# A change to a kernel

A Trainium2 kernel in Tile for eight cores. Each change is traced through the code before it is run; then its result is given, and at the end why.

## The inputs

From the reference program:

~~~python
D_MODEL = 1024
BATCH = 1
SEQ = 1024
DEPTH = 1
D_PLE = 256
D_FF = 2816
NH_M = 4
DV_M = D_MODEL // 8
DK_M = DV_M // 2
CHUNK_M = 64
CONV_W = 4
NH_F = 8
DH_F = D_MODEL // 16
Q_BLOCK = 128
D_MIX = NH_M * DV_M + NH_F * DH_F
IN_SIZES = (2 * NH_M * DK_M, NH_M * DV_M, NH_M * DV_M, 2 * NH_M,
            NH_F * DH_F, NH_F * DH_F, NH_F * DH_F, NH_F)
N_IN = sum(IN_SIZES)
EPS = 1e-6
MLSTM_F_BIAS = 3.0
FOX_F_BIAS = 2.0
kernel_name = "hymba_mlstm_fox_macaron"
_drawn_inputs = setup_float32
def setup_float32(seed: int = 0) -> dict:
    key = jax.random.key(0)
    ks = jax.random.split(key, 24)
    f32 = jnp.float32
    def nrm(k, shape, fan_in):
        return jax.random.normal(k, shape, f32) * fan_in ** -0.5
    def gain(k, n):
        return 1.0 + 0.02 * jax.random.normal(k, (DEPTH, n), f32)
    b_gates = jnp.concatenate(
        [0.1 * jax.random.normal(ks[9], (DEPTH, NH_M), f32),
         MLSTM_F_BIAS + 0.1 * jax.random.normal(ks[10], (DEPTH, NH_M), f32)], axis=-1)
    return {
        "x": jax.random.normal(ks[0], (BATCH, SEQ, D_MODEL), f32),
        "p": jax.random.normal(ks[1], (DEPTH, BATCH, SEQ, D_PLE), f32),
        "ffn1_norm": gain(ks[2], D_MODEL),
        "ffn1_w_gate": nrm(ks[3], (DEPTH, D_MODEL, D_FF), D_MODEL),
        "ffn1_w_up": nrm(ks[4], (DEPTH, D_MODEL, D_FF), D_MODEL),
        "ffn1_w_down": nrm(ks[5], (DEPTH, D_FF, D_MODEL), D_FF),
        "mix_norm": gain(ks[6], D_MODEL),
        "w_in": nrm(ks[7], (DEPTH, D_MODEL, N_IN), D_MODEL),
        "conv_qk": nrm(ks[8], (DEPTH, CONV_W, 2 * NH_M * DK_M), CONV_W),
        "b_mlstm_gates": b_gates,
        "b_fox_f": FOX_F_BIAS + 0.1 * jax.random.normal(ks[11], (DEPTH, NH_F), f32),
        "mlstm_out_norm": gain(ks[12], NH_M * DV_M),
        "fox_out_norm": gain(ks[13], NH_F * DH_F),
        "w_out": nrm(ks[14], (DEPTH, D_MIX, D_MODEL), D_MIX),
        "ffn2_norm": gain(ks[15], D_MODEL),
        "ffn2_w_gate": nrm(ks[16], (DEPTH, D_MODEL, D_FF), D_MODEL),
        "ffn2_w_up": nrm(ks[17], (DEPTH, D_MODEL, D_FF), D_MODEL),
        "ffn2_w_down": nrm(ks[18], (DEPTH, D_FF, D_MODEL), D_FF),
        "ple_gate_norm": gain(ks[19], D_MODEL),
        "w_ple_gate": nrm(ks[20], (DEPTH, D_MODEL, D_MODEL), D_MODEL),
        "w_ple_proj": nrm(ks[21], (DEPTH, D_PLE, D_MODEL), D_PLE),
        "ple_proj_norm": gain(ks[22], D_MODEL),
        "final_norm": 1.0 + 0.02 * jax.random.normal(ks[23], (D_MODEL,), f32),
    }
def setup_float32(seed=0):
    import zlib
    import numpy as np
    out = dict(_drawn_inputs(seed))
    spreads = {}
    factors = {'ffn1_norm': 5.541,
     'mix_norm': 2.888,
     'mlstm_out_norm': 58.832,
     'fox_out_norm': 35.842,
     'ffn2_norm': 8.0,
     'ple_gate_norm': 64.0,
     'ple_proj_norm': 60.92,
     'final_norm': 8.47}
    for name, (base, spread) in spreads.items():
        noise = np.random.default_rng([zlib.crc32(name.encode()), seed]).standard_normal(out[name].shape)
        drawn = base * np.exp(spread * noise) if base else spread * noise
        out[name] = __import__('jax').numpy.asarray(drawn.astype(out[name].dtype))
    for name, factor in factors.items():
        out[name] = (out[name] * factor).astype(out[name].dtype)
    return out
def setup_inputs():
    return {k: jnp.asarray(v).astype(jnp.bfloat16) for k, v in setup_float32(0).items()}
~~~

## The kernel

This version passes the check below. Parts that the changes do not touch are left out, as marked.

~~~python
from contextlib import ExitStack
import concourse.bass as bass
from concourse import mybir
from concourse.libnrt import PhysicalAddress, get_dma_mask_from_physical, logical_to_physical_core_id
ACT = mybir.ActivationFunctionType
ALU = mybir.AluOpType
BF = mybir.dt.bfloat16
HF = mybir.dt.float16
F32 = mybir.dt.float32
AX = mybir.AxisListType
CHIP = [list(range(8))]
D = 1024
KT = D // 128
FF = 1408
FT = FF // 128
CHUNKS = ((0, 2), (2, 3), (5, 4), (9, 2))
EPS = 1e-6
NEG = -1.0e30
def input_shard_spec():
    eight = ("core_a", "core_b", "hbm")
    spec = {"fox_out_norm": (None, eight)}
    for f in ("ffn1", "ffn2"):
        spec[f + "_w_gate"] = (None, None, "hbm")
        spec[f + "_w_up"] = (None, None, "hbm")
        spec[f + "_w_down"] = (None, "hbm", None)
    return spec
def kernel(tc, ins, outs):
    nc = tc.nc
    with ExitStack() as ctx:
        ctx.enter_context(nc.allow_non_contiguous_dma(reason="small strided loads"))
        ctx.enter_context(nc.allow_low_precision("16-bit operands of fp32 accumulations"))
        Kernel(tc, nc, ins, outs[0], ctx).run()
class Kernel:
    def __init__(self, tc, nc, ins, out, ctx):
        self.tc, self.nc, self.ins, self.out = tc, nc, ins, out
        pool = lambda name, bufs: ctx.enter_context(tc.sbuf_pool(name=name, bufs=bufs))
        self.cst = pool("cst", 1)
        self.wts = pool("wts", 1)
        self.act = pool("act", 1)
        self.wk = pool("wk", 2)
        self.ps = ctx.enter_context(tc.psum_pool(name="ps", bufs=1))
    def bank(self, name, shape=(128, 512), dt=F32, tag="misc"):
        return self.ps.tile(list(shape), dt, name=name, tag=tag, bufs=2)
    def rstd(self, ssq, n, name, scale=1.0):
        nc = self.nc
        shape = list(ssq.shape)
        r = self.wk.tile(shape, F32, name=name, tag="rstd" + str(shape[1]))
        q = 1.0 / (scale * scale)
        nc.vector.tensor_scalar(out=r[:], in0=ssq, scalar1=q / n, scalar2=q * EPS, op0=ALU.mult, op1=ALU.add)
        nc.gpsimd.tensor_tensor(out=r[:], in0=r[:], in1=self.mhalf[:].broadcast_to(shape), op=ALU.pow)
        return r
    def row_rstd(self, h, name, hold=None):
        nc = self.nc
        if name == "nm1_r":
            sq = self.act.tile([128, D], BF, name=name + "_sq", tag="x1")
        else:
            sq = self.wk.tile([128, D], BF, name=name + "_sq", tag="sq", bufs=1)
        own = "N" if name == "nm1_r" else ""
        ssq = self.wk.tile([128, 2], F32, name=name + "_ssq", tag="ssq" + own)
# ... lines 60 to 62 left out
        r = self.wk.tile([128, 1], F32, name=name, tag="rstd1" + own)
        i = nc.vector.scalar_tensor_tensor(out=r[:], in0=ssq[:, 0:1], scalar=D * EPS, in1=ssq[:, 1:2], op0=ALU.add, op1=ALU.add)
        if hold:
            self.after(i, hold)
        nc.gpsimd.tensor_tensor(out=r[:], in0=r[:], in1=self.mhalf[:], op=ALU.pow)
        return r
    def norm_T(self, h, gT, name, lat=2.0, hold=None, tag="misc"):
        nc = self.nc
        r = self.row_rstd(h, name + "_r", hold)
        dr = self.wk.tile([128, 128], HF, name=name + "_d", tag="diagN" if name == "nm1" else "diag")
        nc.vector.tensor_scalar(out=dr[:], in0=self.ident[:], scalar1=r[:], scalar2=D**0.5, op0=ALU.mult, op1=ALU.mult)
        yield 0.0, lat
        uT = self.act.tile([128, KT, 128], HF, name=name + "_T", tag="uTN" if name == "nm1" else "uT", bufs=1 if name == "nm1" else 2)
        g = gT[:].unsqueeze(2).broadcast_to([128, KT, 128])
        for n in range(2):
            pt = self.bank(name + "p", (128, 4, 128), tag=tag)
            for k in range(4):
                kk = n * 4 + k
                nc.tensor.matmul(pt[:, k, :], h[:, kk * 128 : (kk + 1) * 128], dr[:], start=True, stop=True)
            m = 4 - 2 * n
            self.mark[name] = nc.vector.tensor_tensor(out=uT[:, n * 4 : n * 4 + m, :], in0=pt[:, 0:m, :], in1=g[:, n * 4 : n * 4 + m, :], op=ALU.mult)
            for k in range(m, 4):
                nc.scalar.mul(uT[:, n * 4 + k, :], pt[:, k, :], gT[:, n * 4 + k : n * 4 + k + 1])
        yield 0.6, 0.8
        return uT
    def after(self, later, earlier):
        later, earlier = (getattr(i, "ins", i) for i in (later, earlier))
        info = mybir.DependencyInfo(mybir.DependencyClass.NoSync, mybir.DependencyReason.SCHED_ONLY)
        self.tc.add_manual_dep(later, earlier.name, info, reason="issue order")
    def pair_send(self, dst, src):
        tc = self.tc
        with tc.collective(replica_groups=CHIP, shared_outs=[dst], sems=1, alternate_barrier_sems=True) as cc:
            for arm in tc.SwitchCoreId([mybir.EngineType.Pool], n=128):
                me = int(arm)
                pa = PhysicalAddress.from_phys(me ^ 1)
                mask = get_dma_mask_from_physical(me, me ^ 1)
                cc.remote_dma(dst, src, remote_sem=cc.sems[0], pid=pa.pnc, routing_id=pa.rid, dma_engine_mask=mask)
            cc.wait_inc(cc.sems[0], 16, acquire=[dst], expected_ns=2500)
    def gather(self, cc, sem, every, o):
        for arm in self.tc.SwitchCoreId([mybir.EngineType.Pool], n=128):
            rank = arm.logical % 8
            core = lambda r: logical_to_physical_core_id(arm.logical - rank + r)
            masks = [get_dma_mask_from_physical(core(r), core(0)) for r in range(1, 8)]
            if rank:
                root = PhysicalAddress.from_phys(core(0))
                cc.remote_dma(every[:, rank, :], o[:], remote_sem=sem, pid=root.pnc, routing_id=root.rid, dma_engine_mask=masks[rank - 1])
            else:
                cc.wait_entry_barrier(synchronizes=[])
                cc.wait_inc(sem, sum(m.bit_count() for m in masks), acquire=[every[:]], expected_ns=1500)
    def spread(self, dst, src, **pattern):
        tc = self.tc
        with tc.collective(replica_groups=CHIP, shared_outs=[dst], sems=1) as cc:
            inc = cc.remote_dma_broadcast_einops(dst, src, remote_sem=cc.sems[0], **pattern)
            cc.wait_inc(cc.sems[0], inc, acquire=[dst])
    def constants(self):
        nc = self.nc
        c = self.cst
        self.ident = c.tile([128, 128], HF, name="ident")
        nc.gpsimd.memset(self.ident[:], 1.0)
        nc.gpsimd.affine_select(out=self.ident[:], in_=self.ident[:], pattern=[[-1, 128]], compare_op=ALU.is_equal, fill=0.0, base=0, channel_multiplier=1)
        self.identq = c.tile([128, 128], HF, name="identq")
        nc.vector.tensor_scalar_mul(self.identq[:], self.ident[:], 1.0 / 16)
        self.mhalf = c.tile([128, 1], F32, name="mhalf")
        nc.gpsimd.memset(self.mhalf[:], -0.5)
        self.identb = c.tile([128, 128], BF, name="identb")
        nc.vector.tensor_copy(self.identb[:], self.ident[:])
        self.maskq = c.tile([128, 128], BF, name="maskq")
        nc.gpsimd.memset(self.maskq[:], 0.0)
        nc.gpsimd.affine_select(out=self.maskq[:], in_=self.maskq[:], pattern=[[-1, 128]], compare_op=ALU.is_ge, fill=NEG, base=0, channel_multiplier=1)
        self.maskT = c.tile([128, 4, 128], BF, name="maskT")
        nc.gpsimd.memset(self.maskT[:], 0.0)
        nc.gpsimd.affine_select(out=self.maskT[:], in_=self.maskT[:], pattern=[[0, 4], [1, 128]], compare_op=ALU.is_ge, fill=NEG, base=0, channel_multiplier=-1)
        self.neg8 = c.tile([128, 128], HF, name="neg8")
        nc.gpsimd.memset(self.neg8[:], -8.0)
    def core_constants(self):
        nc, ins, c = self.nc, self.ins, self.cst
        pid_f = c.tile([68, 1], F32, name="pidf")
        pid_h = c.tile([68, 1], F32, name="pidh")
        iota = c.tile([68, 16], F32, name="iota")
        nc.gpsimd.iota(iota[:], [[1, 16]], base=0, channel_multiplier=0, allow_small_or_imprecise_dtypes=True)
        tab = nc.dram_tensor("pid_tab", [68, 16], F32, kind="Internal")
        nc.sync.dma_start(out=tab[:, :], in_=iota[:])
        nc.sync.dma_start(out=pid_f[:], in_=tab[:, bass.ds(self.pid, 1)])
        nc.sync.dma_start(out=pid_h[:], in_=tab[:, bass.ds(self.pid // 2, 1)])
        row = c.tile([68, 1], F32, name="rowi")
        nc.gpsimd.iota(row[:], [[1, 1]], base=0, channel_multiplier=1, allow_small_or_imprecise_dtypes=True)
        self.sel = c.tile([68, 2, 4], HF, name="sel")
        for n, cols in enumerate((((pid_h, 0, 1.0), (pid_h, 32, 1.0), (pid_h, 64, 1.0), (pid_f, 4, -1.0)), ((pid_h, 0, 1.0), (pid_h, 0, -1.0), (pid_h, 0, -1.0), (pid_f, 4, -1.0)))):
            for i, (pidt, base, value) in enumerate(cols):
                t = self.sel[:, n, i : i + 1]
                nc.vector.tensor_scalar(out=t, in0=row[:], scalar1=-float(base), scalar2=pidt[:], op0=ALU.add, op1=ALU.is_equal)
                if value != 1.0:
                    nc.vector.tensor_scalar_mul(t, t, value)
        self.selC = c.tile([68, 128], HF, name="selC")
        nc.vector.tensor_scalar_mul(self.selC[:], self.sel[:, 0, 3:4].broadcast_to([68, 128]), 8.0)
        self.selG = c.tile([68, 2, 128], HF, name="selG")
        for n in range(2):
            nc.vector.tensor_scalar_mul(self.selG[:, n, :], self.sel[:, n, 2:3].broadcast_to([68, 128]), -1.0)
        conv = c.tile([128, 2, 4], BF, name="conv")
        nc.gpsimd.memset(conv[0:64, :, :], 0.0)
        src = ins["conv_qk"][0].rearrange("w c -> c w")
        h64 = (self.pid // 2) * 64
        nc.sync.dma_start(out=conv[64:128, 0, :], in_=src[bass.ds(h64, 64), :])
        nc.sync.dma_start(out=conv[64:128, 1, :], in_=src[bass.ds(h64 + 256, 64), :])
        convf = c.tile([128, 2, 4], F32, name="convf")
        nc.vector.tensor_copy(convf[:], conv[:])
        self.taps = c.tile([128, 2, 4, 128], BF, name="taps")
        nc.gpsimd.memset(self.taps[:], 0.0)
        for a in range(2):
            for j in range(4):
                nc.vector.tensor_scalar_mul(self.taps[64:128, a, j, a * 64 : a * 64 + 64], self.ident[64:128, 64:128], convf[64:128, a, j : j + 1])
        b = c.tile([36, 1], BF, name="gb")
        nc.gpsimd.memset(b[:], 0.0)
        bm, bf = ins["b_mlstm_gates"], ins["b_fox_f"]
        nc.sync.dma_start(out=b[0:4, :], in_=bm[:, 4:8].rearrange("o c -> c o"))
        nc.sync.dma_start(out=b[4:12, :], in_=bf[:, :].rearrange("o c -> c o"))
        nc.sync.dma_start(out=b[32:36, :], in_=bm[:, 0:4].rearrange("o c -> c o"))
        self.gbias = c.tile([36, 1], F32, name="gbias")
        nc.vector.tensor_copy(self.gbias[:], b[:])
        self.gm = c.tile([128, 512], BF, name="gm")
        self.gf = c.tile([128, 64], BF, name="gf")
    def gain(self, src, tag):
        g = self.cst.tile([128, D], BF, name="g_" + tag, tag="g_" + tag)
        self.nc.sync.dma_start(out=g[:], in_=src.partition_broadcast(128))
        return g
    def gain_T(self, name):
        b = self.cst.tile([128, KT], BF, name="gTb_" + name)
        self.nc.sync.dma_start(out=b[:], in_=self.ins[name][0].rearrange("(k p) -> p k", p=128))
        g = self.cst.tile([128, KT], F32, name="gT_" + name)
        self.nc.gpsimd.tensor_copy(g[:], b[:])
        return g
    def load(self, tag, src, shape, after=None):
        t = self.wts.tile(list(shape), BF, name=tag, tag=tag)
        n = -(-shape[1] * shape[2] // 2048)
        step = shape[1] // n
        for o in range(0, shape[1], step):
            e = min(o + step, shape[1])
            self.paced(self.nc.sync.dma_start(out=t[:, o:e, :], in_=src[:, o:e, :]), after)
        return t
    def paced(self, inst, after=None):
        inst = getattr(inst, "ins", inst)
        dep = mybir.DependencyInfo(mybir.DependencyClass.Sync, mybir.DependencyReason.DATA)
        if self.pace and len(self.bulk) >= 2:
            self.tc.add_manual_dep(inst, self.bulk[-2].name, dep, reason="paced load")
        if after is not None:
            self.tc.add_manual_dep(inst, getattr(after, "ins", after).name, dep, reason="load after exchange")
        self.bulk.append(inst)
    def ffn_load(self, f, after=(None,) * 4, extra=None):
        ins = self.ins
        wg, wu, wd = ins[f + "_w_gate"][0], ins[f + "_w_up"][0], ins[f + "_w_down"][0]
        w = {}
        for c, (j0, nj) in enumerate(CHUNKS):
            o, n = j0 * 128, nj * 128
            for nm, src in (("g", wg), ("u", wu)):
                w[nm, c] = self.load(f"w{nm}{c}", src[:, o : o + n].rearrange("(k p) c -> p k c", p=128), (128, KT, n), after[c])
            w["d", c] = self.load(f"wd{c}", wd[o : o + n, :].rearrange("(j p) c -> p j c", p=128), (128, nj, D), after[c])
            if c == 0 and extra:
                extra()
        return w
    def win_load(self):
        nc = self.nc
        src = self.ins["w_in"][0]
        rows = lambda ap: ap.rearrange("(k p) c -> p k c", p=128)
        h = self.hbm
        self.wgate = self.wts.tile([128, KT, 36], BF, name="wgate")
        nc.gpsimd.memset(self.wgate[:], 0.0)
        for o, n, at in ((1540, 4, 0), (3080, 8, 4), (1536, 4, 32)):
            nc.sync.dma_start(out=self.wgate[:, :, at : at + n], in_=rows(src[:, o : o + n]))
# ... lines 231 to 238 left out
        nc.sync.dma_start(out=self.gf[:], in_=self.ins["fox_out_norm"][0].partition_broadcast(128))
    def halves(self, nm, tags, after=None):
        src = self.ins[nm][0]
        return [self.load(tags[n], src[:, n * 512 : (n + 1) * 512].rearrange("(k p) c -> p k c", p=128), (128, KT, 512), after) for n in range(2)]
    def ffn(self, f, w, uT, hold=()):
        nc = self.nc
        pd = [self.ps.tile([128, 512], F32, name=f"{f}pd{n}", tag=f"pd{n}", bufs=1) for n in range(2)]
        def chunk(j):
            c = next(i for i, (o, n) in enumerate(CHUNKS) if o <= j < o + n)
            return c, j - CHUNKS[c][0]
        def down(j, act):
            c, jj = chunk(j)
            for n in range(2):
                nc.tensor.matmul(pd[n][:], act[:], w["d", c][:, jj, n * 512 : (n + 1) * 512], start=(j == 0), stop=(j == FT - 1))
        prev = []
        for j in range(FT):
            c, jj = chunk(j)
            pg = self.bank(f"{f}pg", (128, 2, 128), tag="pg")
            for half, nm in enumerate("gu"):
                for k in range(KT):
                    nc.tensor.matmul(pg[:, half, :], w[nm, c][:, k, jj * 128 : (jj + 1) * 128], uT[:, k, :], start=(k == 0), stop=(k == KT - 1))
            if len(prev) == 2:
                down(*prev.pop(0))
            t = self.wk.tile([128, 128], F32, name=f"{f}t", tag="fft")
            nc.scalar.activation(t[:], pg[:, 0, :], ACT.Tanh, scale=0.5)
            s = self.wk.tile([128, 128], F32, name=f"{f}s", tag="ffs", bufs=1)
            i = nc.vector.scalar_tensor_tensor(out=s[:], in0=t[:], scalar=1.0, in1=pg[:, 0, :], op0=ALU.add, op1=ALU.mult)
            for first, mark in hold:
                if j >= first:
                    self.after(i, self.mark[mark])
            a = self.wk.tile([128, 128], HF, name=f"{f}a", tag="ffa", bufs=3)
            nc.vector.scalar_tensor_tensor(out=a[:], in0=s[:], scalar=1.0 / 32, in1=pg[:, 1, :], op0=ALU.mult, op1=ALU.mult)
            prev.append((j, a))
            yield 1.6, 0.0, 1
        for p in prev:
            down(*p)
        return pd
    def ffn_reduce(self, f, pd, h_in, h):
        nc = self.nc
        send = self.act.tile([128, D], HF, name=f + "send", tag="send")
        recv = self.act.tile([128, D], HF, name=f + "recv", tag="recv")
        nc.vector.tensor_scalar_mul(send[:, 0:512], pd[0][:], 8.0)
        nc.scalar.mul(send[:, 512:1024], pd[1][:], 8.0)
        self.pair_send(recv[:], send[:])
        for n in range(2):
            sl = slice(n * 512, (n + 1) * 512)
            nc.vector.scalar_tensor_tensor(out=h[:, sl], in0=pd[n][:], scalar=8.0, in1=h_in[:, sl], op0=ALU.mult, op1=ALU.add)
        yield 0.4, 3.5
        for n in range(2):
            sl = slice(n * 512, (n + 1) * 512)
            self.mark[f] = nc.vector.tensor_tensor(out=h[:, sl], in0=h[:, sl], in1=recv[:, sl], op=ALU.add)
    def project(self, ph, uT, tag):
# ... lines 291 to 294 left out
        ab = a.tile([12, 128], F32, name="ab", tag="abka")
        gl = a.tile([36, 128], F32, name="gl")
        nc.vector.tensor_scalar(out=gl[:], in0=pgt[:], scalar1=self.gbias[:], scalar2=None, op0=ALU.add)
        send = a.tile([128, 8, 192], HF, name="zsend", tag="zsend")
        recv = a.tile([128, 8, 192], HF, name="zrecv", tag=f"zrecv{ph}")
# ... lines 300 to 303 left out
        dst = send[0:64, :, 0:128].rearrange("p (t two) c -> p t two c", two=2)
# ... lines 305 to 313 left out
        dst = send[64:128, :, 0:128].rearrange("p (t hh two) c -> p t hh two c", t=2, two=2)
# ... lines 315 to 322 left out
        gp = a.tile([68, 2, 128], HF, name="gp")
        nc.vector.tensor_copy(gp[:, 0, :], gr[:])
        nc.vector.tensor_tensor(out=gp[:, 1, :], in0=gr[:], in1=gp[:, 0, :], op=ALU.subtract)
        gall = a.tile([68, 8, 2, 128], HF, name="gall", tag="gall")
# ... lines 327 to 330 left out
        src = pn[:].rearrange("p (s c) -> p s c", s=8)
        sent = nc.scalar.copy(send[:, :, 128:192], src)
        with self.tc.collective(replica_groups=CHIP, shared_outs=[gall[:], recv[:]], sems=1) as cc:
            inc = cc.remote_dma_broadcast_einops(gall[:].rearrange("p s a c -> p s (a c)"), gp[:].rearrange("p a c -> p (a c)"), remote_sem=cc.sems[0], repeat="R p c -> S p R c")
            inc += cc.remote_dma_broadcast_einops(recv[:], send[:], remote_sem=cc.sems[0], rearrange="R p S c -> S p R c")
            cc.wait_inc(cc.sems[0], inc, acquire=[gall[:], recv[:]])
        yield 1.8, 0.0
        po = self.bank("pzo", tag=tag)
        for k in range(KT):
            nc.tensor.matmul(po[:], uT[:, k, :], self.win["o"][:, k, :], start=(k == 0), stop=(k == KT - 1))
        t = self.wk.tile([128, 512], F32, name="to", tag="w512")
        i = nc.scalar.activation(t[:], po[:], ACT.Tanh, scale=0.5)
        self.after(i, sent)
        go = a.tile([128, 512], HF, name="go", tag=f"go{ph}")
# ... lines 345 to 350 left out
    def gates(self, ph, gall):
# ... lines 352 to 354 left out
        ends = a.tile([68, 4], F32, name="ends")
        nc.vector.tensor_tensor(out=ends[:], in0=g[:, :, 0, 127], in1=g[:, :, 1, 127], op=ALU.add)
        O = self.O
        nc.vector.tensor_tensor_scan(O[:, b0 + 1 : b0 + 5], ends[:], self.zer[0:68, :], O[:, b0 : b0 + 1], ALU.add, ALU.add)
        oh = a.tile([68, 2, 4], HF, name="oh")
        nc.vector.tensor_copy(oh[:, 0, :], O[:, b0 : b0 + 4])
        self.mark["oh", ph] = nc.vector.tensor_tensor(out=oh[:, 1, :], in0=O[:, b0 : b0 + 4], in1=oh[:, 0, :], op=ALU.subtract)
        def select(out, pairs):
            for i, (l, r) in enumerate(pairs):
                nc.tensor.matmul(out, l, r, start=(i == 0), stop=(i == len(pairs) - 1))
# ... lines 365 to 376 left out
        E = a.tile([128, 4, 128], F32, name="E", tag="E")
# ... lines 378 to 384 left out
        cb = a.tile([128, 512], F32, name="cb", tag=f"cb{ph}")
# ... lines 386 to 391 left out
    def conv(self, ph, recv):
# ... lines 393 to 407 left out
        th = self.wk.tile([128, 512], F32, name="th", tag="w512")
        pf = pcv[:].rearrange("p j c -> p (j c)")
        nc.scalar.activation(th[:], pf, ACT.Tanh, scale=0.5)
        qm = a.tile([64, 512], BF, name="qm")
        km = a.tile([64, 512], BF, name="km")
# ... lines 413 to 418 left out
    def mlstm(self, ph, recv, qm, km, E, sendY):
        nc, a = self.nc, self.act
        b0 = ph * 4
        F, W, G = (self.col[:, b0 : b0 + 4, i] for i in range(3))
        negR = self.negR
        ex = a.tile([128, 4, 4], F32, name="ex")
# ... lines 425 to 430 left out
        va = a.tile([128, 4, 65], HF, name="va")
# ... lines 432 to 437 left out
        ka = a.tile([128, 4, 64], BF, name="ka", tag="abka")
# ... lines 439 to 443 left out
        PT = a.tile([128, 512], BF, name="PT")
# ... lines 445 to 465 left out
        num = a.tile([128, 4, 65], F32, name="num")
# ... lines 467 to 471 left out
        den = a.tile([128, 4], F32, name="den")
# ... lines 473 to 475 left out
        h = a.tile([128, 4, 64], F32, name="hm", tag="hm")
        nc.vector.tensor_tensor(out=h[:], in0=num[:, :, 0:64], in1=den[:].unsqueeze(2).broadcast_to([128, 4, 64]), op=ALU.mult)
        sq = a.tile([128, 4, 64], HF, name="hsq", tag="hsq")
        nc.vector.scalar_tensor_tensor(out=sq[:], in0=h[:], scalar=1.0 / 128, in1=h[:], op0=ALU.mult, op1=ALU.mult)
        ssq = a.tile([128, 4, 1], F32, name="hssq")
        nc.vector.tensor_reduce(ssq[:, :, 0], sq[:], AX.X, ALU.add)
        two = lambda ap, c: ap.unsqueeze(2).broadcast_to([128, 4, 2, c])
# ... lines 483 to 487 left out
    def fox(self, ph, recv, sendY):
# ... lines 489 to 493 left out
        mp = a.tile([128, 4, 2], F32, name="mp")
        dg = a.tile([128, 4, 128], HF, name="dg")
        for i in range(4):
            for part in range(ph + 1):
                nb = i + 1 if part == ph else 4
                S = self.bank("S", tag="s1")
# ... lines 500 to 504 left out
                junk = self.wk.tile([128, 512], BF, name="junk", tag="junk", bufs=1)
# ... lines 506 to 516 left out
        P = a.tile([128, 3328], HF, name="P", tag="P")
        for j in range(n_all):
            i0 = max(0, j - b0)
            w = (4 - i0) * 128
            S = self.bank("ST", tag="s1")
# ... lines 522 to 535 left out
        rs = a.tile([128, 4], F32, name="rs")
        nc.vector.reciprocal(rs[:], po[:, :, 64])
        o = a.tile([128, 4, 64], F32, name="of", tag="hm")
        nc.vector.tensor_tensor(out=o[:], in0=po[:, :, 0:64], in1=rs[:].unsqueeze(2).broadcast_to([128, 4, 64]), op=ALU.mult)
        sq = a.tile([128, 4, 64], HF, name="osq", tag="hsq")
        nc.vector.scalar_tensor_tensor(out=sq[:], in0=o[:], scalar=1.0 / 64, in1=o[:], op0=ALU.mult, op1=ALU.mult)
        ssq = a.tile([128, 4], F32, name="ossq")
# ... lines 543 to 545 left out
        sy = sendY[0][:].rearrange("p (j two) c -> p j two c", two=2)
        two = lambda ap: ap.unsqueeze(2).broadcast_to([128, 4, 2, 64])
        nc.vector.tensor_tensor(out=sy[:, :, :, 0:64], in0=two(o[:]), in1=r[:].unsqueeze(2).unsqueeze(3).broadcast_to([128, 4, 2, 64]), op=ALU.mult)
        yield (1.4 if ph else 0.7), 0.0
    def mix_out(self, ph, sendY, go, h):
        nc, a = self.nc, self.act
        yf = a.tile([128, 8, 64], HF, name="recvF")
        rm = a.tile([128, 8, 68], HF, name="recvM")
        tc = self.tc
        with tc.collective(replica_groups=CHIP, shared_outs=[yf[:], rm[:]], sems=1) as cc:
            inc = sum(cc.remote_dma_broadcast_einops(d[:], s[:], remote_sem=cc.sems[0], rearrange="R p S c -> S p R c") for d, s in ((yf, sendY[0]), (rm, sendY[1])))
            cc.wait_inc(cc.sems[0], inc, acquire=[yf[:], rm[:]])
        yield 0.0, 3.5
        ssq = a.tile([128, 4], F32, name="yssq")
        nc.vector.tensor_reduce(ssq[:], rm[:, :, 64:66].rearrange("p (h two) o -> p h two o", two=2), AX.XY, ALU.add)
        ym = a.tile([128, 4, 128], HF, name="ym")
        self.mark["ym", ph] = nc.vector.tensor_tensor(out=ym[:].rearrange("p h (two c) -> p (h two) c", two=2), in0=rm[:, :, 0:64], in1=go[:].rearrange("p (s c) -> p s c", s=8), op=ALU.mult)
        r = self.rstd(ssq[:], 1, "yr")
        self.mark["ymr", ph] = nc.vector.tensor_tensor(out=ym[:], in0=ym[:], in1=r[:].unsqueeze(2).broadcast_to([128, 4, 128]), op=ALU.mult)
        yield 0.0, 1.5
        yT = a.tile([128, KT, 128], HF, name="yT")
        for n in (1, 0):
            pt = self.bank("yTp", (128, 4, 128), HF)
            for k in range(4):
                nc.tensor.transpose(pt[:, k, :], yf[:, 2 * k : 2 * k + 2, :] if n else ym[:, k, :], self.ident[:])
            if n:
                nc.scalar.copy(yT[:, 4:8, :], pt[:])
            else:
                self.mark["yT", ph] = nc.vector.tensor_copy(yT[:, 0:4, :], pt[:])
        yield 0.6, 0.6
        for n in range(2):
            pw = self.bank("pw")
            for k in (4, 5, 6, 7, 0, 1, 2, 3):
                self.mark["pw", ph] = nc.tensor.matmul(pw[:], yT[:, k, :], self.wout[n][:, k, :], start=(k == 4), stop=(k == 3))
            sl = slice(n * 512, (n + 1) * 512)
            nc.vector.tensor_tensor(out=h[:, sl], in0=pw[:], in1=h[:, sl], op=ALU.add)
        yield 3.5, 0.5
    def ple(self, ph, g, wp, pr):
        nc, a = self.nc, self.act
        pt = self.bank("ppT", (128, 2, 128), BF)
        for k in range(2):
            nc.tensor.transpose(pt[:, k, :], pr[:, k * 128 : (k + 1) * 128], self.identb[:])
        pT = self.wk.tile([128, 2, 128], BF, name="pT_sb", tag="pT", bufs=1)
        nc.vector.tensor_copy(pT[:], pt[:])
        pleh = a.tile([128, D], HF, name="pleh", tag=f"x{ph}")
        sq = self.wk.tile([128, D], BF, name="plesq", tag="sq", bufs=1)
        ssq = a.tile([128, 2], F32, name="plessq")
        for n in range(2):
            sl = slice(n * 512, (n + 1) * 512)
            pp = self.bank("pple")
            for k in range(2):
                nc.tensor.matmul(pp[:], pT[:, k, :], wp[:, k, sl], start=(k == 0), stop=(k == 1))
            nc.scalar.activation(sq[:, sl], pp[:], ACT.Square, accum_out=ssq[:, n : n + 1])
            nc.vector.tensor_tensor(out=pleh[:, sl], in0=pp[:], in1=g[:, sl], op=ALU.mult)
        s1 = a.tile([128, 1], F32, name="ples1")
        nc.vector.tensor_tensor(out=s1[:], in0=ssq[:, 0:1], in1=ssq[:, 1:2], op=ALU.add)
        r = self.rstd(s1[:], D, "pler", 0.5)
        nc.vector.tensor_scalar_mul(pleh[:], pleh[:], r[:])
        yield 1.0, 0.0
        return pleh
    def gate_norm(self, ph, h, gg):
        nc, a = self.nc, self.act
        r = self.row_rstd(h, f"n3{ph}_r")
        nc.vector.tensor_scalar_mul(r[:], r[:], 256.0)
        uT = a.tile([128, KT, 128], HF, name=f"n3{ph}_T", tag="uT", bufs=2)
        g = gg[:].unsqueeze(2).broadcast_to([128, KT, 128])
        for n in range(2):
            pt = self.bank(f"n3{ph}p", (128, 4, 128))
            for k in range(4):
                kk = n * 4 + k
                nc.tensor.matmul(pt[:, k, :], h[:, kk * 128 : (kk + 1) * 128], self.identq[:], start=True, stop=True)
            m = 4 - 2 * n
            nc.vector.tensor_tensor(out=uT[:, n * 4 : n * 4 + m, :], in0=pt[:, 0:m, :], in1=g[:, n * 4 : n * 4 + m, :], op=ALU.mult)
            for k in range(m, 4):
                nc.scalar.mul(uT[:, n * 4 + k, :], pt[:, k, :], gg[:, n * 4 + k : n * 4 + k + 1])
        yield 0.6, 0.8
        return uT, r
    def finish(self, ph, h, uT, r, pleh, gfin, tag, cc, every):
        nc = self.nc
        ssq = self.wk.tile([128, 3], F32, name=f"n4{ph}_ssq", tag="ssq3")
        sq = self.wk.tile([128, D], BF, name=f"n4{ph}_sq", tag="sq", bufs=1)
        for i, (o, w) in enumerate(((0, 512), (512, 256), (768, 256))):
            n, c = o // 512, o % 512
            pw = self.bank("pgate", tag=tag)
            for k in range(KT):
                nc.tensor.matmul(pw[:, 0:w], uT[:, k, :], self.wple[n][:, k, c : c + w], start=(k == 0), stop=(k == KT - 1))
            sl = slice(o, o + w)
            t = self.wk.tile([128, 512], F32, name="tg", tag="w512")
            nc.scalar.activation(t[:, 0:w], pw[:, 0:w], ACT.Tanh, scale=r[:])
            d = nc.vector.scalar_tensor_tensor(out=t[:, 0:w], in0=t[:, 0:w], scalar=1.0, in1=pleh[:, sl], op0=ALU.add, op1=ALU.mult)
            if ph == 0:
                self.after(d, self.mark["ffn21"])
            nc.vector.tensor_tensor(out=h[:, sl], in0=t[:, 0:w], in1=h[:, sl], op=ALU.add)
            nc.scalar.activation(sq[:, sl], h[:, sl], ACT.Square, accum_out=ssq[:, i : i + 1])
            if i == 1:
                nc.vector.scalar_tensor_tensor(out=ssq[:, 0:1], in0=ssq[:, 0:1], scalar=D * EPS, in1=ssq[:, 1:2], op0=ALU.add, op1=ALU.add)
            yield w / 256, 0.0
        rf = self.wk.tile([128, 1], F32, name=f"n4{ph}_r", tag="rstd1")
        nc.vector.tensor_tensor(out=rf[:], in0=ssq[:, 0:1], in1=ssq[:, 2:3], op=ALU.add)
        nc.gpsimd.tensor_tensor(out=rf[:], in0=rf[:], in1=self.mhalf[:], op=ALU.pow)
        o = self.wk.tile([128, 512], BF, name="o", tag=f"o{ph}", bufs=1)
        cols = bass.ds(self.vhbm * 512, 512)
        nc.vector.scalar_tensor_tensor(out=o[:], in0=h[:, cols], scalar=rf[:], in1=gfin[:, cols], op0=ALU.mult, op1=ALU.mult)
        self.gather(cc, cc.sems[ph], every, o)
        dst = self.out[0, ph * 512 : ph * 512 + 512, :].rearrange("(r p) (two c) -> p r two c", p=128, two=2)
        src = every[:].rearrange("p (r two) c -> p r two c", two=2)
        with self.tc.If(self.pid == 0):
            nc.sync.dma_start(out=dst[:, :, 1, :], in_=src[:, :, 1, :])
            nc.sync.dma_start(out=dst[:, 1:4, 0, :], in_=src[:, 1:4, 0, :])
            nc.sync.dma_start(out=dst[:, 0, 0, :], in_=o[:])
        yield 0.0, 0.0
    def run(self):
        nc, ins, a, c = self.nc, self.ins, self.act, self.cst
        self.bulk, self.pace = [], False
        self.mark = {}
        self.pid = nc.sync.partition_id()
        self.hbm = self.pid % 2
        pair = self.pid // 2
        self.vhbm = nc.vector.partition_id() % 2
        x = []
        for ph in range(2):
            x.append(a.tile([128, D], BF, name=f"x{ph}", tag=f"x{ph}"))
        rows = lambda t, ph: t[bass.ds(pair * 128 + ph * 512, 128), :]
        nc.sync.dma_start(out=x[0][:], in_=rows(ins["x"][0], 0))
        self.constants()
        gain_g1 = self.gain_T("ffn1_norm")
        w1 = self.ffn_load("ffn1", extra=lambda: nc.sync.dma_start(out=x[1][:], in_=rows(ins["x"][0], 1)))
        g1, gmix = gain_g1, self.gain_T("mix_norm")
        self.pace = True
        self.win_load()
        g2, gg = (self.gain_T(n) for n in ("ffn2_norm", "ple_gate_norm"))
        self.rows = a.tile([68, 128], F32, name="rows")
        nc.gpsimd.memset(self.rows[:], 0.0)
        self.zer = c.tile([128, 4], F32, name="zer")
        nc.gpsimd.memset(self.zer[:], 0.0)
        self.col = a.tile([128, 8, 4], F32, name="col")
        self.negR = a.tile([128, 9], F32, name="negR")
        nc.gpsimd.memset(self.negR[:, 0:1], 0.0)
        self.O = a.tile([68, 9], F32, name="O")
        nc.gpsimd.memset(self.O[:], 0.0)
        self.C = a.tile([64, 7, 65], F32, name="C")
        self.Cb = a.tile([64, 7, 65], BF, name="Cb")
        self.vf = a.tile([128, 8, 65], HF, name="vf")
        nc.gpsimd.memset(self.vf[:, :, 64:65], 1.0)
        self.cb, self.zrecv = [], []
        h = [a.tile([128, D], HF, name=f"h{ph}", tag=f"h{ph}") for ph in range(2)]
        state = {}
        def ffn1(ph):
            hold = ((4, "ffn10"),) if ph else ()
            pd = yield from self.ffn("ffn1", w1, state["n1", ph], hold)
            yield from self.ffn_reduce(f"ffn1{ph}", pd, x[ph], h[ph])
        def n1(ph):
            state["n1", ph] = yield from self.norm_T(x[ph], g1, f"n1{ph}", hold=self.mark["n10"] if ph else None)
        def z(ph):
            tag = "pg" if ph else "misc"
            uT = yield from self.norm_T(h[ph], gmix, f"nm{ph}", hold=self.mark["dg", 0] if ph else None, tag=tag)
            state["z", ph] = yield from self.project(ph, uT, tag)
            self.zrecv.append(state["z", ph][0])
        def mixer(ph):
            recv, go, gall = state["z", ph]
            sy = a.tile([128, 8, 64], HF, name="sendF", tag=f"sendF{ph}"), a.tile([128, 8, 68], HF, name="sendM", tag=f"sendM{ph}")
            nc.vector.memset(sy[1][:, :, 66:68], 0.0)
            state["y", ph] = sy, go
            qm, km = yield from self.conv(ph, recv)
            E = yield from self.gates(ph, gall)
            state["mix", ph] = qm, km, E
        def heads(ph):
            recv, sy = state["z", ph][0], state["y", ph][0]
            yield self.mlstm(ph, recv, *state["mix", ph], sy)
            yield from self.fox(ph, recv, sy)
        def mix_out(ph):
            yield from self.mix_out(ph, *state["y", ph], h[ph])
        def n2(ph):
            state["n2", ph] = yield from self.norm_T(h[ph], g2, f"n2{ph}", hold=None if ph else self.mark["oh", 1])
        def ple():
            state["pleh"] = []
            for ph in range(2):
                pr = a.tile([128, 256], BF, name="prow", tag=f"prow{ph}")
                nc.sync.dma_start(out=pr[:], in_=rows(ins["p"][0, 0], ph))
                p = yield from self.ple(ph, state["gp"], state["wp"], pr)
                state["pleh"].append(p)
            state["gfin"] = self.gain(ins["final_norm"][:], "a")
            nc.vector.tensor_scalar_mul(state["gfin"][:], state["gfin"][:], D**0.5)
        def ffn2(ph):
            pd = yield from self.ffn("ffn2", state["w2"], state["n2", ph], () if ph else ((0, ("oh", 1)), (6, ("ym", 1))))
            yield from self.ffn_reduce(f"ffn2{ph}", pd, h[ph], h[ph])
        def n3(ph):
            state["n3", ph] = yield from self.gate_norm(ph, h[ph], gg)
        def finish(ph, cc, every):
            yield from self.finish(ph, h[ph], *state["n3", ph], state["pleh"][ph], state["gfin"], "misc" if ph else "s1", cc, every)
        interleave(n1(0))
        interleave(n1(1))
        interleave(ffn1(0))
        interleave(z(0))
        interleave(ffn1(1))
        self.wout = self.halves("w_out", ("wout0", "wout1"))
        state["w2"] = self.ffn_load("ffn2")
        state["gp"] = self.gain(ins["ple_proj_norm"][0], "a")
        interleave(mixer(0))
        interleave(heads(0))
        interleave(mix_out(0))
        interleave(z(1))
        state["wp"] = self.load("win_m", ins["w_ple_proj"][0].rearrange("(k p) c -> p k c", p=128), (128, 2, D))
        self.wple = self.halves("w_ple_gate", ("win_f", "win_v"))
        interleave(mixer(1))
        interleave(n2(0))
        interleave(heads(1))
        interleave(ple())
        interleave(mix_out(1))
        interleave(n2(1))
        interleave(ffn2(0))
        interleave(n3(0))
        interleave(ffn2(1))
        interleave(n3(1))
        every = [self.wts.tile([128, 8, 512], BF, name=f"every{ph}", tag="win_o" if ph else "wout0") for ph in range(2)]
        with self.tc.collective(replica_groups=CHIP, shared_outs=[e[:] for e in every], sems=2, alternate_barrier_sems=True) as cc:
            for ph in range(2):
                interleave(finish(ph, cc, every[ph]))
def interleave(*chains):
    now = 0.0
    live = [[0.0, 0, float(i), c] for i, c in enumerate(chains)]
    while live:
        ready = [e for e in live if e[0] <= now]
        if not ready:
            now = min(e[0] for e in live)
            continue
        e = min(ready, key=lambda e: (e[1], e[2]))
        try:
            step = next(e[3])
        except StopIteration:
            live.remove(e)
            continue
        if not isinstance(step, tuple):
            live.append([now, 0, e[2] - 0.1, step])
            continue
        cost, lat, *rank = step
        now += cost
        e[0], e[1] = now + lat, rank[0] if rank else 0
~~~

## The check

Each version is built for the chip and then run in the instruction-level simulator with its race detector on. The run must end, and the outputs must be finite and agree with the reference within bounds. A version can fail by a data race, a semaphore race, a deadlock, NaN or inf, wrong values, a read of memory that it has not written, or a refusal by the build. The simulator fills memory that was never written with NaN and refuses most reads of bytes that still belong to an earlier tile. Tile gives a tile its slot at its first write; tiles of one tag take their slots in the order in which the code first writes them, while other ready work may be reordered; a deadlock over slots is found when the kernel is built.

## Change 1, to the kernel above

~~~diff
--- before.py
+++ after.py
@@ -105,7 +105,7 @@
             masks = [get_dma_mask_from_physical(core(r), core(0)) for r in range(1, 8)]
             if rank:
                 root = PhysicalAddress.from_phys(core(0))
-                cc.remote_dma(every[:, rank, :], o[:], remote_sem=sem, pid=root.pnc, routing_id=root.rid, dma_engine_mask=masks[rank - 1])
+                cc.remote_dma(every[:, rank - 1, :], o[:], remote_sem=sem, pid=root.pnc, routing_id=root.rid, dma_engine_mask=masks[rank - 1])
             else:
                 cc.wait_entry_barrier(synchronizes=[])
                 cc.wait_inc(sem, sum(m.bit_count() for m in masks), acquire=[every[:]], expected_ns=1500)
@@ -182,8 +182,8 @@
         self.gm = c.tile([128, 512], BF, name="gm")
         self.gf = c.tile([128, 64], BF, name="gf")
     def gain(self, src, tag):
-        g = self.cst.tile([128, D], BF, name="g_" + tag, tag="g_" + tag)
-        self.nc.sync.dma_start(out=g[:], in_=src.partition_broadcast(128))
+        g = self.cst.tile([128, 512], BF, name="g_" + tag, tag="g_" + tag)
+        self.nc.sync.dma_start(out=g[:], in_=src[bass.ds(self.hbm * 512, 512)].partition_broadcast(128))
         return g
     def gain_T(self, name):
         b = self.cst.tile([128, KT], BF, name="gTb_" + name)
@@ -587,16 +587,16 @@
             nc.tensor.transpose(pt[:, k, :], pr[:, k * 128 : (k + 1) * 128], self.identb[:])
         pT = self.wk.tile([128, 2, 128], BF, name="pT_sb", tag="pT", bufs=1)
         nc.vector.tensor_copy(pT[:], pt[:])
-        pleh = a.tile([128, D], HF, name="pleh", tag=f"x{ph}")
+        pleh = a.tile([128, 512], HF, name="pleh", tag=f"x{ph}")
         sq = self.wk.tile([128, D], BF, name="plesq", tag="sq", bufs=1)
         ssq = a.tile([128, 2], F32, name="plessq")
         for n in range(2):
-            sl = slice(n * 512, (n + 1) * 512)
             pp = self.bank("pple")
             for k in range(2):
-                nc.tensor.matmul(pp[:], pT[:, k, :], wp[:, k, sl], start=(k == 0), stop=(k == 1))
-            nc.scalar.activation(sq[:, sl], pp[:], ACT.Square, accum_out=ssq[:, n : n + 1])
-            nc.vector.tensor_tensor(out=pleh[:, sl], in0=pp[:], in1=g[:, sl], op=ALU.mult)
+                nc.tensor.matmul(pp[:], pT[:, k, :], wp[:, n, k, :], start=(k == 0), stop=(k == 1))
+            nc.scalar.activation(sq[:, n * 512 : (n + 1) * 512], pp[:], ACT.Square, accum_out=ssq[:, n : n + 1])
+            if n == 0:
+                nc.vector.tensor_tensor(out=pleh[:], in0=pp[:], in1=g[:], op=ALU.mult)
         s1 = a.tile([128, 1], F32, name="ples1")
         nc.vector.tensor_tensor(out=s1[:], in0=ssq[:, 0:1], in1=ssq[:, 1:2], op=ALU.add)
         r = self.rstd(s1[:], D, "pler", 0.5)
@@ -620,40 +620,47 @@
                 nc.scalar.mul(uT[:, n * 4 + k, :], pt[:, k, :], gg[:, n * 4 + k : n * 4 + k + 1])
         yield 0.6, 0.8
         return uT, r
-    def finish(self, ph, h, uT, r, pleh, gfin, tag, cc, every):
-        nc = self.nc
-        ssq = self.wk.tile([128, 3], F32, name=f"n4{ph}_ssq", tag="ssq3")
+    def finish(self, ph, h, uT, r, pleh, gfin, tag):
+        nc = self.nc
+        hf = self.act.tile([128, 512], HF, name=f"hf{ph}", tag=f"hf{ph}")
+        o = self.act.tile([128, 258], F32, name="o", tag=f"o{ph}")
+        rows, ssq = o[:, 0:256].bitcast(HF), o[:, 256:258]
         sq = self.wk.tile([128, D], BF, name=f"n4{ph}_sq", tag="sq", bufs=1)
-        for i, (o, w) in enumerate(((0, 512), (512, 256), (768, 256))):
-            n, c = o // 512, o % 512
-            pw = self.bank("pgate", tag=tag)
+        for i in range(2):
+            pw = self.bank("pgate", (128, 256), tag=tag)
+            sl = slice(i * 256, i * 256 + 256)
             for k in range(KT):
-                nc.tensor.matmul(pw[:, 0:w], uT[:, k, :], self.wple[n][:, k, c : c + w], start=(k == 0), stop=(k == KT - 1))
-            sl = slice(o, o + w)
+                nc.tensor.matmul(pw[:], uT[:, k, :], self.wple[:, k, sl], start=(k == 0), stop=(k == KT - 1))
             t = self.wk.tile([128, 512], F32, name="tg", tag="w512")
-            nc.scalar.activation(t[:, 0:w], pw[:, 0:w], ACT.Tanh, scale=r[:])
-            d = nc.vector.scalar_tensor_tensor(out=t[:, 0:w], in0=t[:, 0:w], scalar=1.0, in1=pleh[:, sl], op0=ALU.add, op1=ALU.mult)
+            nc.scalar.activation(t[:, 0:256], pw[:], ACT.Tanh, scale=r[:])
+            d = nc.vector.scalar_tensor_tensor(out=t[:, 0:256], in0=t[:, 0:256], scalar=1.0, in1=pleh[:, sl], op0=ALU.add, op1=ALU.mult)
             if ph == 0:
                 self.after(d, self.mark["ffn21"])
-            nc.vector.tensor_tensor(out=h[:, sl], in0=t[:, 0:w], in1=h[:, sl], op=ALU.add)
-            nc.scalar.activation(sq[:, sl], h[:, sl], ACT.Square, accum_out=ssq[:, i : i + 1])
-            if i == 1:
-                nc.vector.scalar_tensor_tensor(out=ssq[:, 0:1], in0=ssq[:, 0:1], scalar=D * EPS, in1=ssq[:, 1:2], op0=ALU.add, op1=ALU.add)
-            yield w / 256, 0.0
-        rf = self.wk.tile([128, 1], F32, name=f"n4{ph}_r", tag="rstd1")
-        nc.vector.tensor_tensor(out=rf[:], in0=ssq[:, 0:1], in1=ssq[:, 2:3], op=ALU.add)
-        nc.gpsimd.tensor_tensor(out=rf[:], in0=rf[:], in1=self.mhalf[:], op=ALU.pow)
-        o = self.wk.tile([128, 512], BF, name="o", tag=f"o{ph}", bufs=1)
-        cols = bass.ds(self.vhbm * 512, 512)
-        nc.vector.scalar_tensor_tensor(out=o[:], in0=h[:, cols], scalar=rf[:], in1=gfin[:, cols], op0=ALU.mult, op1=ALU.mult)
-        self.gather(cc, cc.sems[ph], every, o)
-        dst = self.out[0, ph * 512 : ph * 512 + 512, :].rearrange("(r p) (two c) -> p r two c", p=128, two=2)
-        src = every[:].rearrange("p (r two) c -> p r two c", two=2)
+            nc.vector.tensor_tensor(out=hf[:, sl], in0=t[:, 0:256], in1=h[:, bass.ds(self.vhbm * 512 + i * 256, 256)], op=ALU.add)
+            nc.scalar.activation(sq[:, sl], hf[:, sl], ACT.Square, scale=D**-0.5, accum_out=ssq[:, i : i + 1])
+            nc.vector.tensor_tensor(out=rows[:, sl], in0=hf[:, sl], in1=gfin[:, sl], op=ALU.mult)
+        return o
+    def store(self, ph, o, every):
+        nc = self.nc
+        ssq = self.wk.tile([128, 8, 2], F32, name="fssq", tag="fssq", bufs=1)
+        nc.vector.tensor_copy(ssq[:, 0, :], o[:, 256:258])
+        nc.vector.tensor_copy(ssq[:, 1:8, :], every[:, :, 256:258])
+        r = self.wk.tile([128, 4], F32, name=f"n4{ph}_s", tag="fs")
+        nc.vector.tensor_reduce(r[:], ssq[:].rearrange("p (j two) c -> p j two c", two=2), AX.XY, ALU.add)
+        r = self.rstd(r[:], 1, f"n4{ph}_r")
+        fin = self.wts.tile([128, 4, D], BF, name=f"fin{ph}", tag="wout1" if ph else "win_v")
+        dst = self.out[0, ph * 512 : ph * 512 + 512, :].rearrange("(r p) c -> p r c", p=128)
+        for j in (0, 3, 1, 2):
+            for half in range(2):
+                src = (every[:, 2 * j + half - 1, 0:256] if j + half else o[:, 0:256]).bitcast(HF)
+                to = fin[:, j, half * 512 : half * 512 + 512]
+                if j == 3:
+                    nc.scalar.mul(to, src, r[:, j : j + 1])
+                else:
+                    nc.vector.tensor_scalar_mul(to, src, r[:, j : j + 1])
         with self.tc.If(self.pid == 0):
-            nc.sync.dma_start(out=dst[:, :, 1, :], in_=src[:, :, 1, :])
-            nc.sync.dma_start(out=dst[:, 1:4, 0, :], in_=src[:, 1:4, 0, :])
-            nc.sync.dma_start(out=dst[:, 0, 0, :], in_=o[:])
-        yield 0.0, 0.0
+            for j in (0, 1, 3, 2):
+                nc.sync.dma_start(out=dst[:, j, :], in_=fin[:, j, :])
     def run(self):
         nc, ins, a, c = self.nc, self.ins, self.act, self.cst
         self.bulk, self.pace = [], False
@@ -725,14 +732,11 @@
                 p = yield from self.ple(ph, state["gp"], state["wp"], pr)
                 state["pleh"].append(p)
             state["gfin"] = self.gain(ins["final_norm"][:], "a")
-            nc.vector.tensor_scalar_mul(state["gfin"][:], state["gfin"][:], D**0.5)
         def ffn2(ph):
             pd = yield from self.ffn("ffn2", state["w2"], state["n2", ph], () if ph else ((0, ("oh", 1)), (6, ("ym", 1))))
             yield from self.ffn_reduce(f"ffn2{ph}", pd, h[ph], h[ph])
         def n3(ph):
             state["n3", ph] = yield from self.gate_norm(ph, h[ph], gg)
-        def finish(ph, cc, every):
-            yield from self.finish(ph, h[ph], *state["n3", ph], state["pleh"][ph], state["gfin"], "misc" if ph else "s1", cc, every)
         interleave(n1(0))
         interleave(n1(1))
         interleave(ffn1(0))
@@ -745,8 +749,11 @@
         interleave(heads(0))
         interleave(mix_out(0))
         interleave(z(1))
-        state["wp"] = self.load("win_m", ins["w_ple_proj"][0].rearrange("(k p) c -> p k c", p=128), (128, 2, D))
-        self.wple = self.halves("w_ple_gate", ("win_f", "win_v"))
+        state["wp"] = self.wts.tile([128, 2, 2, 512], BF, name="wp", tag="win_m")
+        for n in range(2):
+            cols = bass.ds(((self.pid + n) % 2) * 512, 512)
+            self.paced(nc.sync.dma_start(out=state["wp"][:, n, :, :], in_=ins["w_ple_proj"][0][:, cols].rearrange("(k p) c -> p k c", p=128)))
+        self.wple = self.load("win_f", ins["w_ple_gate"][0][:, bass.ds(self.hbm * 512, 512)].rearrange("(k p) c -> p k c", p=128), (128, KT, 512))
         interleave(mixer(1))
         interleave(n2(0))
         interleave(heads(1))
@@ -757,10 +764,16 @@
         interleave(n3(0))
         interleave(ffn2(1))
         interleave(n3(1))
-        every = [self.wts.tile([128, 8, 512], BF, name=f"every{ph}", tag="win_o" if ph else "wout0") for ph in range(2)]
+        every = [self.wts.tile([128, 7, 258], F32, name=f"every{ph}", tag="wout0" if ph else "win_o") for ph in range(2)]
+        for e in every:
+            nc.gpsimd.memset(e[:], 0.0)
         with self.tc.collective(replica_groups=CHIP, shared_outs=[e[:] for e in every], sems=2, alternate_barrier_sems=True) as cc:
+            o = []
             for ph in range(2):
-                interleave(finish(ph, cc, every[ph]))
+                o.append(self.finish(ph, h[ph], *state["n3", ph], state["pleh"][ph], state["gfin"], "misc" if ph else "s1"))
+                self.gather(cc, cc.sems[ph], every[ph], o[ph])
+            for ph in range(2):
+                self.store(ph, o[ph], every[ph])
 def interleave(*chains):
     now = 0.0
     live = [[0.0, 0, float(i), c] for i, c in enumerate(chains)]
~~~

### Trace

1. Hunks, in order.
   - `gather`: destination row becomes `rank - 1`.
   - `gain`: tile `g_a` shrinks to [128, 512], loaded at `self.hbm * 512`.
   - `ple`: `pleh` is [128, 512]; `wp` is indexed `[:, n, k, :]`; the gain multiply runs only for n = 0.
   - `finish`: no longer a generator; new `hf{ph}` and `o{ph}` in `act`; two 256-column trips; no norm.
   - `store`: new; tags `fssq`, `fs`, `rstd4`, and `fin` in `win_v`/`wout1`.
   - `run`: the sqrt(D) scaling of `gfin` and the `finish` wrapper go; `wp` is loaded by two DMAs into `win_m`, `wple` by one load into `win_f`; `every` is [128, 7, 258] F32, memset; both gathers precede both stores.

2. Gather indices. `if rank:` admits ranks 1 to 7, so rows 0 to 6 of a 7-row tile are written: rank 1 to row 0, rank 4 to row 3, rank 7 to row 6. The source `o[:]` and the destination row are both [128, 258] F32. The root waits for `sum(m.bit_count() for m in masks)` over the same seven masks the senders use, on `cc.sems[ph]`, one semaphore per phase. Two waits cannot share increments.

3. Gain. `ins["ple_proj_norm"][0]` and `ins["final_norm"][:]` are both one-dimensional, so `src[bass.ds(self.hbm * 512, 512)]` takes 512 values, broadcast to 128 partitions. `self.hbm` comes from `nc.sync.partition_id()` and the DMA is on sync. Both calls share slot `g_a`; the second comes after both `self.ple` calls in code order, so its first write waits for the `g[:]` reads of those calls.

4. `wp`. For core 5: n = 0 gives (5 + 0) % 2 = 1, columns 512 to 1023; n = 1 gives columns 0 to 511. So `wp[:, 0]` is always the core's own half. The destination `[:, n, :, :]` is [128, 2, 512], matching the rearranged source. The tile is 2·2·512·2 = 4096 bytes, equal to the former 2·1024·2. In `ple`, the squares of both halves enter `ssq` columns 0 and 1, and s1 is still the full row sum. `pleh` gets own-half product with own-half `g[:]`. Could n = 1 leave part of `pleh` unwritten? It has only 512 columns, all written at n = 0 by `out=pleh[:]`.

5. `wple`. `load` with shape (128, 8, 512) gives n = 2 and step 4: rows 0–3 and 4–7, every row covered. `finish` reads `self.wple[:, k, sl]` with sl 0:256 and 256:512, both inside.

6. `finish`, trip 0: `pw` is 256 fp32 columns, 1 KiB, within a bank; eight matmuls, start at k = 0, stop at k = 7. Tanh writes `t[:, 0:256]`, which is exactly what the next instruction reads. The residual is `h[:, bass.ds(self.vhbm * 512 + i * 256, 256)]` on vector, with a value made by `nc.vector.partition_id()`. For an odd core the columns are 512:768, then 768:1024: the last ends at 1024, in bounds, and matches the half in `wple`, `pleh` and `gfin`. `rows` is 256 fp32 words viewed as 512 halves; both trips fill it, and `accum_out` fills words 256 and 257. So all 258 words of `o` are written before `gather` sends it.

7. Operand rules. The stationary operand `uT` is HF and the moving one BF, as in the former matmul here. Vector reads one PSUM operand at most in `ple`, and none in `finish`. All SBUF inputs start at partition 0, so no differing-quadrant pair of the kind the Trainium skill (VectorE: DVE Perf Modes) describes arises. The bitcast rows start at offset 1032·row bytes, a multiple of 2.

8. Range of `rows` in fp16: `hf` times a gain near 8.47. Half-scaled FFN terms (`8.0` on pd, whose operand carries 1/16) and gains of about 36 to 61 put `hf` at tens to a few hundred. The product is some thousands, under 65504. No overflow is visible, and fp16 rounding is finer than the BF output.

9. Norm arithmetic. Square with `scale=D**-0.5` makes each accumulator a sum of h²/1024. In `store`, two halves times two accumulators sum to the mean over 1024 columns. `rstd(r[:], 1, ...)` adds EPS and raises to -0.5. Formerly sqrt(D)·(sum + D·EPS)^-0.5, which is the same number; removing the `D**0.5` multiply of `gfin` is therefore matched.

10. `store` indices. `ssq[:, 0, :]` is own data, `ssq[:, 1:8, :]` is [128, 7, 2] from `every`. Slot number equals rank; pair j is ranks 2j and 2j + 1. `src` for j = 0, half 0 is `o`; j = 0, half 1 is row 0 (rank 1); j = 1, half 0 is row 1 (rank 2); j = 3, half 1 is row 6 (rank 7). Output rows j·128 agree with `pair * 128 + ph * 512`. All eight column blocks of `fin` are written before the four DMAs.

11. Unwritten memory on cores 1 to 7? There `store` reads `every` outside the `If`, and no peer writes it. `nc.gpsimd.memset(e[:], 0.0)` covers all 7·258 words first; r becomes about 1000, finite, and the zero rows stay zero. The row 0 block multiplies own `rows` by own partial rstd: finite as well, with BF output.

12. Can a peer's remote write meet the root's memset? The memsets precede `with self.tc.collective(... shared_outs=[e[:] for e in every]`, and the collective holds peers until shared outputs are ready. `gall`, one tag over both phases, already needs that readiness to follow earlier local accesses of the bytes. Reads on the root follow `cc.wait_inc(... acquire=[every[:]])`. The root's `wait_entry_barrier(synchronizes=[])` and its two calls per collective are unaltered. The barrier's internals are not printed; the ordering rests on `shared_outs`.

13. Slots. `every` takes 7224 bytes in `win_o` and `wout0`. `fin` takes 8192 in `win_v`/`wout1`, which held 8·512·2 = 8192 under the old `halves`. `win_load` is partly left out, but `win["o"]` is last read in `project(1)`, and `wout` in `mix_out(1)`, both before the memsets. `fin1` takes `wout1` likewise. `fssq` has one slot and two uses: phase 1's first write waits for phase 0's reduce, which needs nothing later. `o0`, `o1`, `hf0`, `hf1` are single uses. No cycle appears. Net growth is near 1 KiB: about 2 KiB for `hf`, 1 KiB back from `g_a`; the total cannot be formed from the printed code.

14. Removed yields. `interleave(finish(...))` ran one chain alone, so its yields ordered nothing. The old `ssq3` and `rf` go with all their readers. `self.mark["ffn21"]` is set in `ffn2(1)`, before `finish`.

15. Forecast: shapes, ranks, halves and scaling all close. The riskiest access is the root's memset of `every` against remote writes, closed by `shared_outs=[e[:] for e in every]` on a collective opened after the memset; on other cores the same memset closes the read of bytes no peer writes. Residual doubt lies in barrier internals and the small space growth. The version should pass.

Verdict before the run: it passes the check (chance of passing: 82 in 100).

### Result

The version passed the check.

## Why change 1 passed

A near version produced NaN or inf:

~~~text
concourse.bass_interp.WorkerFailure: Worker process crashed during simulation: 3 (exit code 1), 7 (exit code 1), 8 (exit code 1)
Worker 3 raised bass_rust.NonfiniteError: o_3009 has 6 nan elements, 0.009084302325581396%
(The other workers' errors are in this exception's `raised`, and on stderr.)
~~~

From that version to this one:

~~~diff
--- before.py
+++ after.py
@@ -624,6 +624,6 @@
         nc = self.nc
         hf = self.act.tile([128, 512], HF, name=f"hf{ph}", tag=f"hf{ph}")
-        o = self.act.tile([128, 516], HF, name="o", tag=f"o{ph}")
-        ssq = o[:, 512:516].bitcast(F32)
+        o = self.act.tile([128, 258], F32, name="o", tag=f"o{ph}")
+        rows, ssq = o[:, 0:256].bitcast(HF), o[:, 256:258]
         sq = self.wk.tile([128, D], BF, name=f"n4{ph}_sq", tag="sq", bufs=1)
         for i in range(2):
@@ -639,11 +639,11 @@
             nc.vector.tensor_tensor(out=hf[:, sl], in0=t[:, 0:256], in1=h[:, bass.ds(self.vhbm * 512 + i * 256, 256)], op=ALU.add)
             nc.scalar.activation(sq[:, sl], hf[:, sl], ACT.Square, scale=D**-0.5, accum_out=ssq[:, i : i + 1])
-            nc.vector.tensor_tensor(out=o[:, sl], in0=hf[:, sl], in1=gfin[:, sl], op=ALU.mult)
+            nc.vector.tensor_tensor(out=rows[:, sl], in0=hf[:, sl], in1=gfin[:, sl], op=ALU.mult)
         return o
     def store(self, ph, o, every):
         nc = self.nc
         ssq = self.wk.tile([128, 8, 2], F32, name="fssq", tag="fssq", bufs=1)
-        nc.vector.tensor_copy(ssq[:, 0, :], o[:, 512:516].bitcast(F32))
-        nc.vector.tensor_copy(ssq[:, 1:8, :], every[:, :, 512:516].bitcast(F32))
+        nc.vector.tensor_copy(ssq[:, 0, :], o[:, 256:258])
+        nc.vector.tensor_copy(ssq[:, 1:8, :], every[:, :, 256:258])
         r = self.wk.tile([128, 4], F32, name=f"n4{ph}_s", tag="fs")
         nc.vector.tensor_reduce(r[:], ssq[:].rearrange("p (j two) c -> p j two c", two=2), AX.XY, ALU.add)
@@ -653,5 +653,5 @@
         for j in (0, 3, 1, 2):
             for half in range(2):
-                src = every[:, 2 * j + half - 1, 0:512] if j + half else o[:, 0:512]
+                src = (every[:, 2 * j + half - 1, 0:256] if j + half else o[:, 0:256]).bitcast(HF)
                 to = fin[:, j, half * 512 : half * 512 + 512]
                 if j == 3:
@@ -765,5 +765,5 @@
         interleave(ffn2(1))
         interleave(n3(1))
-        every = [self.wts.tile([128, 7, 516], HF, name=f"every{ph}", tag="wout0" if ph else "win_o") for ph in range(2)]
+        every = [self.wts.tile([128, 7, 258], F32, name=f"every{ph}", tag="wout0" if ph else "win_o") for ph in range(2)]
         for e in every:
             nc.gpsimd.memset(e[:], 0.0)
~~~

The easiest place to break is the packed tile `o`, which carries 512 fp16 values and two fp32 sums per partition in one send. Here it is `o = self.act.tile([128, 258], F32, ...)`, with the values written through `o[:, 0:256].bitcast(HF)` and the sums into native words `o[:, 256:258]`.

The near version declared `[128, 516]` in HF and put the sums in through a `bitcast(F32)`. The message counts 6 NaN in `o_3009`: 6 of 128·516 = 66048 is the printed 0.009084302325581396%. The count is therefore over the fp16 view, where the low half of an fp32 sum can be any bit pattern, and an exponent field of all ones with a nonzero fraction reads as NaN. The instruction is not named; likely it is the send in `gather`.

The message's count shows that `o` was judged whole in fp16, the dtype it is declared in and in which `gather` sends `o[:]`; the message does not tell the tile's dtype from the access's. Under F32 a pair of fp16 values is non-finite only if its upper half has all five exponent bits and the top three fraction bits set, which is already an fp16 NaN. Finite rows therefore cannot trip it. `every` was retyped likewise. Whether a chip would mind the near version's bytes was not run.

The trace in hindsight. Recounted: 7·258·4 = 7224, 258·4 = 1032, fin 4·1024·2 = 8192, growth 2048 − 1024 plus small tiles.

Steps 2, 6, 9, 10 and 11 decided the pass. The trace missed the near fault: steps 6 and 7 check that the `o` words are written and the view aligned, but never ask in which dtype the packed words are judged. Step 8's finite fp16 rows are half of that answer.

Step 8's magnitudes are an estimate. Step 12 leans on barrier internals and step 13 partly on the left-out `win_load` and `project`. For the simulator, the pass settles its doubts about the barrier and space. Step 2's wait holds later accesses of `every`, as step 12 uses it.

To carry over. When a change packs fp32 words and fp16 values into one sent tile, check whether each part's bits stay finite in the dtype of every view through which they are read, such as the send of the whole tile: finite fp16 pairs do as F32, but fp32 halves need not as fp16.
